# A change to a kernel

A Trainium2 kernel in Tile. Each change is traced through the code before it is run; then its result is given, and at the end why.

## The inputs

From the reference program:

~~~python
D_MODEL = 1024
BATCH = 1
SEQ = 256
DEPTH = 2
CHUNK = 64
Q_BLOCK = 128
HEAD_DIM = 64
N_HEADS_SB = 8
N_HEADS_DIFF = 4
N_HEADS_CHUNK = D_MODEL // HEAD_DIM
D_SB = N_HEADS_SB * HEAD_DIM
D_DIFF = N_HEADS_DIFF * 2 * HEAD_DIM
D_MIX = D_SB + D_DIFF
D_IN_EVEN = 3 * D_SB + 3 * D_DIFF
ROPE_THETA = 500000.0
ROT_DIM = HEAD_DIM // 4
LEFT_CHUNKS = 8
BAND = (LEFT_CHUNKS + 1) * CHUNK
REL_CLIP = 128
N_REL = 2 * REL_CLIP + 1
D_FF_DENSE = 2816
N_EXPERTS = 8
TOP_K = 2
D_FF_EXPERT = 3584
RMS_EPS = 1e-6
N_EVEN = (DEPTH + 1) // 2
N_ODD = DEPTH // 2
kernel_name = 'hybrid_stickbreak_diff_chunkband_moe_trunk'
F32 = jnp.float32
~~~

The reference program's inputs, by name, type and shape:

~~~text
x: float32 [1, 256, 1024]
positions: int32 [1, 256]
ev_attn_norm: float32 [1, 1024]
ev_w_in: float32 [1, 1024, 3072]
ev_q_norm: float32 [1, 64]
ev_k_norm: float32 [1, 64]
ev_lambda_q1: float32 [1, 64]
ev_lambda_k1: float32 [1, 64]
ev_lambda_q2: float32 [1, 64]
ev_lambda_k2: float32 [1, 64]
ev_subln: float32 [1, 128]
ev_w_out: float32 [1, 1024, 1024]
ev_ffn_norm: float32 [1, 1024]
ev_w_gate: float32 [1, 1024, 2816]
ev_w_up: float32 [1, 1024, 2816]
ev_w_down: float32 [1, 2816, 1024]
od_attn_norm: float32 [1, 1024]
od_w_qkv: float32 [1, 1024, 3072]
od_q_norm: float32 [1, 64]
od_k_norm: float32 [1, 64]
od_rel_bias: float32 [1, 16, 257]
od_w_out: float32 [1, 1024, 1024]
od_ffn_norm: float32 [1, 1024]
od_router: float32 [1, 1024, 8]
od_we_gate: float32 [1, 8, 1024, 3584]
od_we_up: float32 [1, 8, 1024, 3584]
od_we_down: float32 [1, 8, 3584, 1024]
~~~

## The kernel

This version passes the check below. Parts that the changes do not touch are left out, as marked.

~~~python
import math
from collections import deque
from contextlib import ExitStack, contextmanager
import concourse.bass as bass
import concourse.tile as tile
from concourse import mybir
from concourse._compat import with_exitstack
F32 = mybir.dt.float32
F32R = mybir.dt.float32r
BF = mybir.dt.bfloat16
I32 = mybir.dt.int32
U32 = mybir.dt.uint32
AF = mybir.ActivationFunctionType
OP = mybir.AluOpType
AX = mybir.AxisListType
EngineType = mybir.EngineType
P = 128
D = 1024
S = 256
T = S // P
KB = D // P
HD = 64
N_DF = 4
FFD = 2816
NE = 8
# ... lines 26 to 33 left out
C_GA0, C_GF0, C_GA1, C_GF1, C_HG, C_DG, C_FREQ, C_RG, C_LAM, C_SUB, C_END = 0, 8, 16, 24, 32, 34, 36, 44, 76, 332, 460
RAW_A, RAW_B, SPLIT = 7, 6, 5
MAIN, OV = 64, 32
GROUPS = P // OV
CAP = MAIN + OV
@with_exitstack
def kernel_body(ctx: ExitStack, tc: tile.TileContext, A: dict, out: bass.AP):
    nc = tc.nc
    consts = ctx.enter_context(tc.tile_pool(name="consts", bufs=1))
    raws = ctx.enter_context(tc.tile_pool(name="raws", bufs=RAW_A))
    wsp = ctx.enter_context(tc.tile_pool(name="wsp", bufs=SPLIT))
    sm = ctx.enter_context(tc.tile_pool(name="sm", bufs=2))
    wide = ctx.enter_context(tc.tile_pool(name="wide", bufs=1))
    psm = ctx.enter_context(tc.tile_pool(name="psm", bufs=2, space=bass.MemoryType.PSUM))
    def mm(o, lhsT, rhs, start, stop):
        nc.tensor.matmul(o, lhsT, rhs, start=start, stop=stop, skip_group_check=True)
# ... lines 50 to 57 left out
    ring = deque([(raws, "raw")] * RAW_A)
    once = set()
# ... lines 60 to 67 left out
    def load_cols(segs, pieces=1):
        raw = []
# ... lines 70 to 80 left out
    def load_rows(w, r0, nr, pieces=1):
        raw = []
# ... lines 83 to 91 left out
        raw = []
# ... lines 93 to 100 left out
    class Blocks:
        def __init__(self, raw):
            self.raw = raw
            self.parts = {}
# ... lines 105 to 121 left out
    class Feed:
        def __init__(self, loads):
            self.loads, self.raw, self.parts, self.at = iter(loads), [], [], 0
        def fill(self, n):
            while len(self.parts) <= n:
                if not self.raw:
                    load, step = next(self.loads, (None, 0))
# ... lines 129 to 136 left out
        def take(self, ahead=SPLIT - 1):
            self.fill(self.at + ahead)
            self.at += 1
            return self.parts[self.at - 1]
    COMPUTE = (EngineType.PE, EngineType.Activation, EngineType.DVE)
    @contextmanager
    def in_order():
        bb = nc.cur_bb
        before = bb.bb.instructions[-1] if bb.bb.instructions else None
# ... lines 146 to 149 left out
        last = {}
        for i in traced[start:]:
            branch = "Conditional" in type(i).__name__
            for engine in COMPUTE if branch else (i.engine,):
                if engine not in COMPUTE:
                    continue
                if engine in last:
                    tc.add_manual_dep(i, last[engine], mybir.DependencyInfo(
# ... lines 158 to 166 left out
    cst = consts.tile([P, C_LAM], F32, name="cst")
# ... lines 168 to 171 left out
    first = [raw_tile() for _ in range(2)]
# ... lines 173 to 186 left out
    ident = consts.tile([P, P], F32, name="ident")
    nc.gpsimd.memset(ident, 1.0)
    nc.gpsimd.affine_select(ident, ident, pattern=[[1, P]], compare_op=OP.is_equal, fill=0.0,
                            base=0, channel_multiplier=-1)
    def rstd_of(ss, n, w, scale=1.0, name="ry"):
# ... lines 192 to 196 left out
        nc.scalar.activation(y, u, AF.Exp, scale=-0.5)
# ... lines 198 to 205 left out
    class Norm:
        def __init__(self, gcol):
            self.hT = [wide.tile([P, KB, S], F32R, name="hT" + s) for s in "hl"]
            self.ss = sm.tile([P, T, 2], F32, name="xss")
            self.gcol = gcol
        def turn(self, kbs):
            for k in kbs[::2]:
                pt = bank("tr").rearrange("p (b s) -> p b s", b=2)
# ... lines 214 to 219 left out
                for b in range(2):
                    last = nc.vector.scalar_tensor_tensor(self.hT[1][:, k + b], pt[:, b], g[b],
                                                          self.hT[0][:, k + b].bitcast(F32), op0=OP.mult, op1=OP.subtract)
            return last.ins
        def squares(self, h, pool, tag, bufs=1):
# ... lines 225 to 227 left out
        def rstd(self):
            ss = sm.tile([P, T], F32, name="xs")
            nc.vector.tensor_tensor(ss, self.ss[:, :, 0], self.ss[:, :, 1], op=OP.add)
            self.rx = rstd_of(ss, D, T, name="rx")
        def __getitem__(self, i):
            t, kb = i
            return self.hT[0][:, kb, t * P:(t + 1) * P], self.hT[1][:, kb, t * P:(t + 1) * P]
    def trans_split(src, nkb, parts):
        for kb in range(0, nkb, 2):
            pt = bank("tr").rearrange("p (b s) -> p b s", b=2)
# ... lines 238 to 241 left out
    def trans_keep(src, dst, scale):
        for b in range(0, 4, 2):
            pt = bank("tr").rearrange("p (b s) -> p b s", b=2)
# ... lines 245 to 249 left out
    def products(norm, wb, plan=None, tag="mm"):
        o = [bank(tag) for _ in range(T)]
        for step in plan or [(t, range(KB)) for t in range(T)]:
            if callable(step):
                step()
            else:
                t, kbs = step
# ... lines 257 to 275 left out
        norm = norm()
# ... lines 277 to 283 left out
    def oT_tiles():
        return [wide.tile([P, KB, S], F32R, name="oT" + s) for s in "hl"]
# ... lines 286 to 288 left out
    with ExitStack() as ph:
        act = ph.enter_context(tc.tile_pool(name="act0", bufs=1, reuse_waits="tile"))
        norm = Norm(C_GA0)
# ... lines 292 to 308 left out
        def head_squares(o):
            ss = sm.tile([P, T, 8], F32, name="hss")
# ... lines 311 to 335 left out
        def diff_scores(hh):
# ... lines 337 to 349 left out
            for m in range(2):
# ... lines 351 to 354 left out
                for t, (a, w) in enumerate(SEG):
                    nc.scalar.activation(e[:, m, a:a + w], zs[m][:, a:a + w], AF.Exp, bias=mx[:, m, t:t + 1],
                                         scale=rm[:, t:t + 1], accum_out=sums[:, m, t:t + 1])
# ... lines 358 to 363 left out
            pt = bank("tr")
# ... lines 365 to 416 left out
        with in_order():
# ... lines 418 to 427 left out
            one = [range(b, b + 1) for b in range(2)]
# ... lines 429 to 440 left out
        nc.gpsimd.affine_select(smask, smask, pattern=[[1, P]], compare_op=OP.is_gt, fill=NEG, base=0,
                                channel_multiplier=-1)
        part = act.tile([P, 2, P], F32, name="part")
        nc.gpsimd.memset(part, -1.0)
        nc.gpsimd.affine_select(part[:, 0], part[:, 0], pattern=[[-1, P]], compare_op=OP.is_ge, fill=0.0, base=0,
                                channel_multiplier=1)
        both = act.tile([P, 2, P], F32R, name="both")
        nc.gpsimd.tensor_copy(both, part)
        suf, negones = both[:, 0], both[:, 1]
        identb = act.tile([P, P], BF, name="identb")
        nc.gpsimd.tensor_copy(identb, ident)
        late = act.tile([P, C_END - C_LAM], F32, name="late")
        nc.sync.dma_start(late, A["small"][:, C_LAM:])
        with tc.issue_after(turned[0]):
# ... lines 455 to 457 left out
            for t in range(T):
                nc.vector.tensor_scalar(ang[:, t, :], cst[:, C_FREQ:C_FREQ + 8], posf[:, t:t + 1], None, op0=OP.mult)
# ... lines 460 to 462 left out
            for nm, sh in (("cos", 0.25), ("sin", 0.0)):
# ... lines 464 to 466 left out
                nc.vector.tensor_scalar(kf, ang, 1.0 / (2.0 * math.pi), sh, op0=OP.mult, op1=OP.add)
                nc.vector.tensor_copy(ki, kf)
                nc.vector.tensor_copy(kf, ki)
                nc.vector.scalar_tensor_tensor(r, kf, -C1, ang, op0=OP.mult, op1=OP.add)
                nc.vector.scalar_tensor_tensor(r, kf, -C2, r, op0=OP.mult, op1=OP.add)
                if sh:
# ... lines 473 to 478 left out
        for m in range(2):
            for i, (nm, half) in enumerate((("cos", 0), ("sin", 1), ("cos", 1), ("sin", 0))):
                g = C_RG + m * ROT + half * 8
                nc.vector.tensor_tensor(rot[:, m, i], cs[nm], cst[:, None, g:g + 8].to_broadcast([P, T, 8]), op=OP.mult)
        dg = act.tile([P, 2], F32, name="dg")
        nc.vector.tensor_scalar(dg[:, 0:1], cst[:, C_DG:C_DG + 1], SCALE, None, op0=OP.mult)
        nc.vector.tensor_copy(dg[:, 1:2], cst[:, C_DG + 1:C_DG + 2])
# ... lines 486 to 519 left out
        acc = [[bank("mm") for _ in range(T)], [bank("za") for _ in range(T)]]
# ... lines 521 to 525 left out
        norm = last_rows(acc, four(oT, 0), Blocks(load_rows(w_out, 0, 4)), 4, lambda: Norm(C_GF0), (act, "sq"))
    with ExitStack() as ph:
        act = ph.enter_context(tc.tile_pool(name="act1", bufs=1, reuse_waits="tile"))
        wg, wu, wd = A["ev_w_gate"][0], A["ev_w_up"][0], A["ev_w_down"][0]
        acc = [[bank("za" if h else "zb") for t in range(T)] for h in range(2)]
        chunks = [(0, 256)] + [(c, 512) for c in range(256, FFD, 512)]
        def gate_up(c0, n, plan=None):
            a = act.tile([P, T, 512], F32, name="a", bufs=2)
# ... lines 534 to 542 left out
            for t in range(T):
                nc.scalar.activation(a[:, t, :n], g[t][:, :n], AF.Silu, scale=norm.rx[:, t:t + 1])
# ... lines 545 to 547 left out
            for t in range(T):
                nc.vector.scalar_tensor_tensor(a[:, t, :n], us[t], norm.rx[:, t:t + 1], a[:, t, :n],
                                               op0=OP.mult, op1=OP.mult)
            aT = [act.tile([P, 4, S], F32R, name="aT" + s, bufs=2) for s in "hl"]
# ... lines 552 to 554 left out
        for c0, n in chunks:
# ... lines 556 to 563 left out
        norm = last_rows(acc, pend[2], Blocks(load_rows(wd, pend[0], 4)), 4, lambda: Norm(C_GA1), (act, "a", 2))
    w_qkv, w_out = A["od_w_qkv"][0], A["od_w_out"][0]
    oT = oT_tiles()
    with ExitStack() as ph:
        act = ph.enter_context(tc.tile_pool(name="act2", bufs=1, reuse_waits="tile"))
        hg = act.tile([P, 2], F32, name="hg")
        nc.vector.tensor_scalar(hg[:, 0:1], cst[:, C_HG:C_HG + 1], SCALE, None, op0=OP.mult)
        nc.vector.tensor_copy(hg[:, 1:2], cst[:, C_HG + 1:C_HG + 2])
        rel = A["rel"]
        wr = act.tile([P, KB, NE], F32, name="wr")
        nc.scalar.dma_start(wr, A["router"])
        split_from(wr16[:, :, 0:NE], wr16[:, :, NE:], wr)
        def band_scores(pr, qT, kT, rq):
            hp = pr % 4
            rb = act.tile([P, 2, S], F32, name="rb", bufs=2)
            nc.gpsimd.dma_start(rb, bass.AP(tensor=rel.tensor, offset=rel.offset + 2 * pr * REL_W + 1,
                                            ap=[[1, P], [REL_W, 2], [1, S]]))
            nc.gpsimd.memset(rb[0:64, :, 0:64], NEG)
            zs = [ztile() for _ in range(2)]
            for j in range(2):
                ps = slice(j * HD, j * HD + HD)
                mm(zs[j][:, 0:P], qT[ps, hp, 0:P], kT[ps, hp, 0:P], True, False)
            for j in range(2):
                ps = slice(j * HD, j * HD + HD)
                mm(zs[j][:, P:384], qT[ps, hp, P:S], kT[ps, hp, :], False, True)
            e = act.tile([P, 2, 384], F32, name="e", bufs=2)
            mx = sm.tile([P, 2, T], F32, name="mx", bufs=4)
            sums = sm.tile([P, 2, T], F32, name="sums", bufs=4)
            eTs = []
            for j in range(2):
                for t, (a, w) in enumerate(SEG):
                    nc.vector.scalar_tensor_tensor(e[:, j, a:a + w], zs[j][:, a:a + w], rq[:, t, 2 * hp + j:2 * hp + j + 1],
                                                   rb[:, j, w - 1::-1], op0=OP.mult, op1=OP.add)
                    nc.vector.tensor_reduce(mx[:, j, t:t + 1], e[:, j, a:a + w], axis=AX.X, op=OP.max, negate=True)
                for t, (a, w) in enumerate(SEG):
# ... lines 599 to 601 left out
                for t, (a, w) in enumerate(SEG):
                    nc.vector.tensor_scalar(e[:, j, a:a + w], e[:, j, a:a + w], sums[:, j, t:t + 1], None, op0=OP.mult)
                pt = bank("tr")
                for b in range(3):
                    nc.tensor.transpose(pt[:, b * P:(b + 1) * P], e[:, j, b * P:(b + 1) * P], ident)
                eT = act.tile([P, 384], F32, name="eT", bufs=8)
                nc.scalar.activation(eT, pt[:, :384], AF.Copy)
                eTs.append(eT)
            return eTs
        def band_out(pr, eTs, v):
            hp = pr % 4
            ov = bank("tr")
            cs = [slice((2 * hp + j) * HD, (2 * hp + j + 1) * HD) for j in range(2)]
            for j in range(2):
                mm(ov[j * HD:(j + 1) * HD, 0:S], v[:, 0, cs[j]], eTs[j][:, 0:S], True, False)
            for j in range(2):
                mm(ov[j * HD:(j + 1) * HD, P:S], v[:, 1, cs[j]], eTs[j][:, S:384], False, True)
            split_from(oT[0][:, pr], oT[1][:, pr], ov[:, :S])
        QT, KT, RQ, V, E = {}, {}, {}, {}, {}
        def qk(half, plan=None):
            n8 = act.tile([P, 2, T, 512], F32, name="qkn", tag="n8")
            QT[half] = act.tile([P, 4, S], F32, name="qT")
            KT[half] = act.tile([P, 4, S], F32, name="kT")
# ... lines 625 to 631 left out
            o = products(norm, Blocks(load_cols([(w_qkv, D + half * 512, 512)])))
# ... lines 633 to 635 left out
            nc.vector.tensor_tensor(k4, k4, r.rearrange("p (t h) -> p t h", t=T)[:, :, :, None]
                                    .to_broadcast([P, T, 8, HD]), op=OP.mult)
# ... lines 638 to 640 left out
        def vv(half):
            V[half] = act.tile([P, T, 512], F32, name="v")
            keep(products(norm, Blocks(load_cols([(w_qkv, 2 * D + half * 512, 512)]))), V[half])
# ... lines 644 to 659 left out
        acc = [[bank("mm") for _ in range(T)], [bank("za") for _ in range(T)]]
# ... lines 661 to 667 left out
    eg, eu, ed = A["od_we_gate"][0], A["od_we_up"][0], A["od_we_down"][0]
    class Chunk:
        def __init__(self, e, c0, n, i):
            self.e, self.c0, self.n, self.i = e, c0, n, i
            self.last = c0 + n == FFE
    def order():
        found = []
        for e in range(0, NE, 2):
            at, num = [0, 0], [0, 0]
            for j, n in (((0, 512), (0, 1024), (1, 1536), (0, 2048), (1, 2048)) if e == 0 else ((0, 1536), (1, 2048), (0, 2048), (1, 1024), (1, 512)) if e == NE - 2 else ((0, 1536), (1, 1536), (0, 2048), (1, 2048))):
                found.append(Chunk(e + j, at[j], n, num[j]))
                at[j] += n
                num[j] += 1
# ... lines 681 to 686 stand in the diff
        nk = max(1, 2048 // n)
        def load():
            r = piece()[:, 0:nk * n].rearrange("p (k c) -> p k c", c=n)
            nc.sync.dma_start(r, w[k * P:(k + nk) * P, c0:c0 + n].rearrange("(kb p) c -> p kb c", p=P))
            return r
        return load
    def rows_piece(w, r0):
        def load():
            r = piece().rearrange("p (j c) -> p j c", j=2)
# ... lines 696 to 708 stand in the diff
        yield from downs(chunks[-1])
    class Pieces:
        def __init__(self, loads, skip=0):
            self.loads, self.tiles = iter(loads), deque()
            for _ in range(skip):
                next(self.loads)
        def more(self, n):
            for _ in range(n):
                load = next(self.loads, None)
                if load:
                    self.tiles.append(load())
        def take(self, n):
            return [self.tiles.popleft() for _ in range(n)]
    with ExitStack() as ph:
        act = ph.enter_context(tc.tile_pool(name="act3", bufs=1, reuse_waits="tile"))
        rawb = ph.enter_context(tc.tile_pool(name="rawb", bufs=RAW_B, reuse_waits="tile"))
        iota8 = act.tile([P, 8], F32, name="iota8")
# ... lines 726 to 732 stand in the diff
                                channel_multiplier=-1)
        nc.gpsimd.memset(ones, 1.0)
        quarter = act.tile([P, 2], F32, name="quarter")
# ... lines 736 to 741 stand in the diff
        pos = act.tile([P, T, NE], F32, name="pos")
# ... lines 743 to 768 stand in the diff
            h = n // 2
            return [(b, min(512, h - b)) for b in range(0, h, 512)]
        def over_width(n):
# ... lines 772 to 785 stand in the diff
                    to, cols = o[k * OV:(k + 1) * OV, 0:w], r[:, k * w:(k + 1) * w]
# ... lines 787 to 793 stand in the diff
                n = min(512, w - b)
                for i in range(n // P):
                    c, j = b + i // 2 * 256, i % 2
                    nc.tensor.transpose(pt[:, i * P:(i + 1) * P], a[:, c + j:c + 2 * P - 1 + j:2], ident)
                nc.scalar.activation(dst[:, b:b + n], pt[:, 0:n], AF.Copy)
        def turn_128(a, w, dst):
            for b in range(0, w, 2 * P):
                pt = banks(1)[0]
                n = min(2 * P, w - b) // P * 2
                for i in range(n):
                    c = b + i // 2 * P + i % 2
                    for h in range(2):
                        mm(pt[h * 64:(h + 1) * 64, i * P:(i + 1) * P], a[:, c:c + P - i % 2:2], ident, True, True)
                for h in range(2):
                    ps = slice(h * 64, (h + 1) * 64)
                    nc.scalar.activation(dst[ps, b:b + n * 64].rearrange("p (i g s) -> p i g s", i=n, g=2),
                                         pt[ps, 0:n * P].rearrange("p (i g q s) -> p i g q s", i=n, g=2, q=2)[:, :, :, h],
                                         AF.Copy)
        def blocks(i0, tiles, w, m):
            found = []
            for i, r in enumerate(tiles, i0):
                for j in range(2):
                    found.append((2 * i + j, r[:, j], (i % (w // 256) * 2 + j) * P + i // (w // 256) * m))
            return found
        def main_down(y, aT, i0, tiles, n, start, stop):
            for f, r, at in blocks(i0, tiles, n // 2, MAIN):
                for k in range(2):
                    mm(y[k * MAIN:(k + 1) * MAIN], aT[:, at:at + MAIN], r[:, k * 512:(k + 1) * 512],
                       start and f == 0, stop and f == n // P - 1)
        def over_down(y, aT, i0, tiles, n, start, stop):
            for f, r, at in blocks(i0, tiles, 256 if by_128(n) else over_width(n), OV):
                if by_128(n):
                    at = ((f // 4 * 2 + f % 2) * 2 + f // 2 % 2) * OV
                for k in range(GROUPS):
                    mm(y[k * OV:(k + 1) * OV, 0:256], aT[:, at:at + OV], r[:, k * 256:(k + 1) * 256],
                       start and f == 0, stop and f == n // P - 1)
        def sums():
            yx = act.tile([P, T, D], F32, name="yx")
            for t in range(T):
                nc.scalar.activation(yx[:, t], x[:, t], AF.Copy)
            room = wide.tile([P, 2, 1024], F32R, name="oTl")
            return (yx, room[:, 0].rearrange("p (i c) -> p i c", i=2),
                    room[:, 1, 0:2 * T * P].rearrange("p (e t s) -> p e t s", e=2, t=T),
# ... lines 837 to 852 stand in the diff
            def turn_over(self):
                pt = banks(1)[0][:, 0:T * P].rearrange("p (t s) -> p t s", t=T)
                with arm(self.rv):
                    self.turned(pt, OV, slice(MAIN, CAP))
                    for r in range(2):
                        nc.scalar.activation(total[3][:, r], pt, AF.Copy, scale=quarter[:, r:r + 1])
            def add_to(self, t, h, o):
                s = slice(h * 512, h * 512 + 512)
                yx = total[0][:, t, s]
                nc.vector.scalar_tensor_tensor(yx, o, comb[:, t, self.e:self.e + 1], yx, op0=OP.mult, op1=OP.add)
            def split(self):
                split_from(total[1][:, 0], total[1][:, 1], self.y)
            def split_over(self, yy):
                split_from(yy[:, 0], yy[:, 1], self.yo[:, 0:256])
            def main_sums(self, os, t, stop):
                for i in range(2):
                    for k in range(2):
                        ps = slice(k * MAIN, (k + 1) * MAIN)
                        mm(os[k], self.dT[ps, t], total[1][ps, i], i == 0, stop and i == 1)
            def over_sums(self, os, yy, start):
                for t in range(T):
                    for r in range(2):
                        for i in range(2):
                            for h in range(2):
                                ps = slice(h * P // 2, (h + 1) * P // 2)
                                mm(os[t][h][:, r * 256:(r + 1) * 256], total[3][ps, r, t], yy[ps, i], start and i == 0,
                                   i == 1)
            def add(self, t):
                os = banks(2)
# ... lines 882 to 884 left out
            def add_over(self, yy):
                self.split_over(yy)
                os = [banks(2) for _ in range(T)]
# ... lines 888 to 891 left out
            def finish(self, over):
                yy = split_room()
                self.split()
                with arm(self.rv):
                    over()
                    self.split_over(yy)
                os = [banks(2) for _ in range(T)]
                for t in range(T):
                    self.main_sums(os[t], t, self.rv is not None)
                with arm(self.rv):
                    self.over_sums(os, yy, False)
                for t in range(T):
                    for k in range(2):
                        self.add_to(t, k, os[t][k])
                        s = slice(k * 512, k * 512 + 512)
                        nc.sync.dma_start(out[t * P:(t + 1) * P, s], total[0][:, t, s])
        def split_room():
            pool, tag = ring[0]
            ring.rotate(-1)
            return pool.tile([P, 2, 2, 512], F32R, name=tag)[:, 0, :, 0:256]
        @contextmanager
        def arm(rv):
            if rv is None:
                yield
                return
            with tc.If(rv > MAIN):
                with in_order():
# ... lines 919 to 926 stand in the diff
            return found
        def activate(a, os, n, us=None):
            for o, (c, w) in zip(os, parts(n)):
                if us:
# ... lines 931 to 939 stand in the diff
                turn(turned.pop()[:, 0:n], n, aTs[0][i % 2])
            def turn_over(i):
                n = chunks[i].n
                (turn_128 if by_128(n) else turn)(ao, over_width(n), aTs[1][i % 2])
            def down(i, turns=None):
                q = chunks[i]
                x, cuts = found[q.e], spans(q.n // 256)
                for p, (i0, m) in enumerate(cuts):
                    dn = feed.take(m)
                    final = q.last and p == len(cuts) - 1
                    main_down(x.y, aTs[0][i % 2], i0, dn, q.n, q.i == 0, q.last)
                    def over():
                        over_down(x.yo, aTs[1][i % 2], i0, dn, q.n, q.i == 0, q.last)
                    if turns and not p:
                        turn_main(turns)
                    if final and i == len(chunks) - 1:
                        x.finish(over)
# ... lines 957 to 959 left out
                        yy = act.tile([P, 2, 512], F32R, name="a")[:, :, 0:256]
                    same = turns and not p and chunks[turns].e == q.e
                    with arm(x.rv):
                        over()
                        if same:
                            turn_over(turns)
                        if final:
                            x.add_over(yy)
                    if turns and not p and not same:
                        with arm(found[chunks[turns].e].rv):
                            turn_over(turns)
# ... lines 971 to 982 stand in the diff
                            mid[2]()
# ... lines 984 to 990 stand in the diff
            for i, q in enumerate(chunks):
                x, n = found[q.e], q.n
                done = first and not i
                before = ready.pop() if ready else None
                m = len(parts(n))
                ow = over_width(n)
                part = ao[:, 0:ow]
                def gate():
                    turned.insert(0, act.tile([P, 1024], F32, name="a"))
                    activate(turned[0], g, n)
                if done:
                    turned.append(act.tile([P, 1024], F32, name="a"))
                else:
                    g = banks(m)
# ... lines 1005 to 1010 stand in the diff
                    a = turned[0]
                    if done:
                        g = banks(1)
                        first(g[0], 0)
                        nc.scalar.activation(a[:, 0:n // 2], g[0][:, 0:n // 2], AF.Copy)
                    activate(a, u, n, True)
                def up_over():
                    if done:
                        go = banks(1)[0]
                        first(go, 1)
                        nc.scalar.activation(part, go[:, 0:ow], AF.Copy)
# ... lines 1022 to 1045 stand in the diff
            end = [ring.pop() for _ in range(2)]
            ring.extend([(rawb, "rawb")] * RAW_B)
            ring.extend(end)
            yield lambda: load_cols([(eg[0], 0, 512)]), 2
        feed = Feed(loads())
        rooms = []
        flow = ExitStack()
        flow.enter_context(in_order())
        aT = four(oT, 1)
        def out_rows(h, f):
            for t in range(T):
                ts = slice(t * P, (t + 1) * P)
                mm3(acc[h][t], (aT[0][:, f, ts], aT[1][:, f, ts]), w2[f][h], False, f == 3)
        w2 = []
        for f in range(4):
# ... lines 1061 to 1066 stand in the diff
        pieces = Pieces(pieces_of(), 2)
        pieces.more(RAW_A + RAW_B - 2)
        feed.fill(5)
        out_rows(1, 1)
        norm.turn(LOW)
        feed.fill(6)
        out_rows(1, 2)
        out_rows(1, 3)
        norm.squares(0, act, "a")
# ... lines 1076 to 1081 stand in the diff
                for kb in kbs:
                    mm(pz, wr16[:, kb], norm.hT[j][:, kb], kb == 0 and j == 0, kb == KB - 1 and j == 1)
        g = [bank("mm") for _ in range(T)]
        wg = []
        def gate(t, p):
            if len(wg) <= p:
                wg.append(feed.take(0))
            for i in range(2):
                kb = 2 * p + i
                mm3(g[t], norm[t, kb], wg[p][i], kb == 0, kb == KB - 1)
        logits(LOW)
        gate(0, 0)
# ... lines 1094 to 1098 left out
        zT = act.tile([P, 512], F32, name="a")[0:2 * NE, 0:S]
        nc.vector.tensor_copy(zT, pz)
        gate(1, 1)
        pl = bank("zb")[:, :T * NE].rearrange("p (t e) -> p t e", t=T)
        for t in range(T):
            for i in range(2):
                mm(pl[:, t], zT[:, t * P:(t + 1) * P], ident[0:2 * NE, i * NE:(i + 1) * NE], i == 0, i == 1)
        gate(0, 2)
        m8 = act.tile([P, T, 8], F32, name="m8")
        i8 = act.tile([P, T, 8], U32, name="i8")
        if8 = act.tile([P, T, 8], F32, name="if8")
        for t in range(T):
            nc.vector.max(out=m8[:, t], in_=pl[:, t])
        for t in range(T):
            nc.vector.max_index(out=i8[:, t], in_max=m8[:, t], in_values=pl[:, t])
        nc.vector.tensor_copy(if8, i8)
        oh = act.tile([P, T, 2, 8], F32, name="oh")
        for t in range(T):
            nc.vector.tensor_tensor(oh[:, t], iota8[:, None, :].to_broadcast([P, 2, 8]),
                                    if8[:, t, 0:2, None].to_broadcast([P, 2, 8]), op=OP.is_equal)
        selb = act.tile([P, T, NE], BF, name="selb")
        nc.vector.tensor_tensor(selb, oh[:, :, 0], oh[:, :, 1], op=OP.add)
        nc.vector.tensor_tensor(sel, oh[:, :, 0], oh[:, :, 1], op=OP.add)
# ... lines 1122 to 1127 stand in the diff
        mm(pp[:, 0], tri, selb[:, 0], True, True)
        mm(pp[:, 1], tri, selb[:, 1], True, False)
        mm(pp[:, 1], ones, selb[:, 0], False, True)
        mm(pp[:, 2], ones, selb[:, 0], True, False)
        mm(pp[:, 2], ones, selb[:, 1], False, True)
        gate(1, 2)
        gate(0, 3)
        nc.vector.tensor_copy(pos, pp[:, 0:T])
# ... lines 1136 to 1142 stand in the diff
        nc.vector.tensor_copy(most, mo)
        for t in range(T):
            nc.scalar.activation(gt[:, t, 1:2], gt[:, t, 0:1], AF.Exp, scale=norm.rx[:, t:t + 1])
        act_set("silu_and_others")
# ... lines 1147 to 1155 stand in the diff
        for t in range(T):
            nc.vector.tensor_scalar(comb[:, t], oh[:, t, 0], gt[:, t, 2:3], None, op0=OP.mult)
            nc.vector.scalar_tensor_tensor(comb[:, t], oh[:, t, 1], gt[:, t, 3:4], comb[:, t], op0=OP.mult, op1=OP.add)
        st2 = wide.tile([P, 2, 1024], F32, name="hTh")
        aTs = [[st2[:, i] for i in range(2)], [sh[:, i] for i in range(2)]]
        rooms.append(act.tile([P, KB, CAP], F32, name="xg"))
# ... lines 1162 to 1169 stand in the diff
            w, n, ss = (OV, GROUPS, slice(MAIN, CAP)) if g else (MAIN, 2, slice(0, MAIN))
# ... lines 1171 to 1193 stand in the diff
    import numpy as np
    import concourse.bacc as _bacc
    import concourse.tile as _tile
    from concourse.bass_utils import run_bass_kernel_spmd as _run
    nc = _bacc.Bacc("TRN2", target_bir_lowering=False, num_devices=1)
    one = {n: np.asarray(a)[0] for n, a in inputs.items()}
    arrays = {n: np.ascontiguousarray(inputs[n]) for n in _BIG}
    arrays["x"] = np.ascontiguousarray(one["x"])
    arrays["positions"] = np.ascontiguousarray(one["positions"].reshape(T, P).T)
    arrays["router"] = np.ascontiguousarray(one["od_router"].reshape(KB, P, NE).transpose(1, 0, 2))
    arrays["rel"] = np.pad(one["od_rel_bias"], ((0, 0), (0, REL_W - one["od_rel_bias"].shape[1])), mode="edge")
    def every(row):
        return np.broadcast_to(row, (P, row.shape[0]))
    freq = np.power(THETA, -np.arange(0, ROT, 2) / ROT).astype(np.float32)
    arrays["small"] = np.ascontiguousarray(np.concatenate(
        [one[n].reshape(KB, P).T for n in ("ev_attn_norm", "ev_ffn_norm", "od_attn_norm", "od_ffn_norm")]
        + [np.tile(one[n], 2)[:, None] for n in ("od_q_norm", "od_k_norm")]
        + [np.tile(np.concatenate([np.ones(ROT, np.float32), one[n][ROT:]]), 2)[:, None]
           for n in ("ev_q_norm", "ev_k_norm")]
        + [every(freq)] + [every(one[n][:ROT]) for n in ("ev_q_norm", "ev_k_norm")]
        + [every(one[n]) for n in ("ev_lambda_q1", "ev_lambda_k1", "ev_lambda_q2", "ev_lambda_k2", "ev_subln")],
        axis=1))
# ... lines 1216 to 1218 left out
    out = nc.dram_tensor("out_0", (S, D), F32, kind="ExternalOutput").ap()
# ... lines 1220 to 1222 left out
    return r.results[0]["out_0"].reshape(1, S, D)
~~~

## The check

Each version is built for the chip and then run in the instruction-level simulator with its race detector on. The run must end, and the outputs must be finite and agree with the reference within bounds. A version can fail by a data race, a semaphore race, a deadlock, NaN or inf, wrong values, a read of memory that it has not written, or a refusal by the build. The simulator fills memory that was never written with NaN and refuses most reads of bytes that still belong to an earlier tile. Tile gives a tile its slot at its first write; tiles of one tag take their slots in the order in which the code first writes them, while other ready work may be reordered; a deadlock over slots is found when the kernel is built.

## Change 1, to the kernel above

~~~diff
--- before.py
+++ after.py
@@ -681,6 +681,11 @@
             assert at == [FFE, FFE]
         return found
     chunks = order()
+    def starts(i):
+        q = chunks[i + 1] if i + 1 < len(chunks) else None
+        return [] if not q or q.i or q.e % 2 else [q.e, q.e + 1]
+    def spans(n):
+        return [(i, min(4, n - i)) for i in range(0, n, 4)]
     def piece():
         return raw_tile().rearrange("p a b -> p (a b)")
     def cols_piece(w, c0, n, k):
@@ -696,13 +701,24 @@
             nc.sync.dma_start(r, w[r0:r0 + 2 * P, :].rearrange("(p j) c -> p j c", j=2))
             return r
         return load
+    def brought(es):
+        def load():
+            r = piece()
+            for j, e in enumerate(es):
+                nc.gpsimd.indirect_dma_start(out=r[0:CAP, j * D:(j + 1) * D], out_offset=None, in_=stored[:, :],
+                                             in_offset=bass.IndirectOffsetOnAxis(ap=lists[e][0][0:CAP, 0:1], axis=0))
+            return r
+        return load
     def pieces_of():
         def downs(q):
             for r in range(q.c0, q.c0 + q.n, 2 * P):
                 yield rows_piece(ed[q.e], r)
-        for q, before in zip(chunks, [None] + chunks):
-            for w in (eg[q.e], eu[q.e]):
-                for k in range(0, KB, max(1, 2048 // q.n)):
+        for i, (q, before) in enumerate(zip(chunks, [None] + chunks)):
+            nk = max(1, 2048 // q.n)
+            for up, w in enumerate((eg[q.e], eu[q.e])):
+                for k in range(0, KB, nk):
+                    if up and starts(i) and k == spans(KB // nk)[-1][0] * nk:
+                        yield brought(starts(i))
                     yield cols_piece(w, q.c0, q.n, k)
             if before:
                 yield from downs(before)
@@ -726,7 +742,7 @@
         nc.gpsimd.iota(iota8, pattern=[[1, 8]], base=0, channel_multiplier=0, allow_small_or_imprecise_dtypes=True)
         slots = act.tile([P, CAP], F32, name="slots")
         nc.gpsimd.iota(slots, pattern=[[1, CAP]], base=0, channel_multiplier=0, allow_small_or_imprecise_dtypes=True)
-        both = act.tile([P, 2, P], BF, name="both", tag="disp", bufs=2)
+        both = act.tile([P, 2, P], BF, name="both", tag="disp")
         tri, ones = both[:, 0], both[:, 1]
         nc.gpsimd.memset(tri, 1.0)
         nc.gpsimd.affine_select(tri, tri, pattern=[[1, P]], compare_op=OP.is_gt, fill=0.0, base=0,
@@ -736,6 +752,9 @@
         nc.gpsimd.memset(quarter, 0.0)
         for k in range(GROUPS):
             nc.gpsimd.memset(quarter[k * OV:(k + 1) * OV, k % 2:k % 2 + 1], 1.0)
+        token = act.tile([P, T, 2], F32, name="token")
+        nc.gpsimd.iota(token[:, :, 0], pattern=[[P, T]], base=0, channel_multiplier=1,
+                       allow_small_or_imprecise_dtypes=True)
         comb = act.tile([P, T, NE], F32, name="comb")
         sel = act.tile([P, T, NE], F32, name="sel")
         selx = act.tile([P, T, NE], F32, name="selx")
@@ -743,26 +762,38 @@
         count = act.tile([P, NE], I32, name="count")
         most = act.tile([P, 1], I32, name="most")
         aos = act.tile([P, 512], F32, name="aos")
-        def dispatch(e):
-            dt = act.tile([P, T, CAP], F32, name="disp", bufs=2)
-            dx = act.tile([P, T, CAP], F32, name="dispx")
-            for o, value in ((dx, selx), (dt, sel)):
+        def one_hot(o, e, value):
+            for t in range(T):
+                nc.vector.tensor_scalar(o[:, t], slots, pos[:, t, e:e + 1], value[:, t, e:e + 1], op0=OP.is_equal,
+                                        op1=OP.mult)
+            return o
+        def hot(e):
+            return one_hot(act.tile([P, T, CAP], F32, name="disp"), e, sel)
+        def scaled(xg, o, k):
+            nc.vector.tensor_tensor(xg[:, k:k + 4], o[:, :, 0:CAP],
+                                    cst[:, C_GF1 + k:C_GF1 + k + 4, None].to_broadcast([P, 4, CAP]), op=OP.mult)
+        def gather(dx, xg, k):
+            o = banks(1)[0].rearrange("p (b s) -> p b s", b=4)
+            for b in range(4):
                 for t in range(T):
-                    nc.vector.tensor_scalar(o[:, t], slots, pos[:, t, e:e + 1], value[:, t, e:e + 1], op0=OP.is_equal,
-                                            op1=OP.mult)
-            return dt, dx
-        class Rows:
-            def __init__(self, e, room):
-                self.dt, self.dx = dispatch(e)
-                self.xg = room
-            def gather(self, kbs):
-                o = banks(1)[0].rearrange("p (b s) -> p b s", b=4)
-                for b, kb in enumerate(kbs):
-                    for t in range(T):
-                        mm(o[:, b, 0:CAP], x[:, t, kb * P:(kb + 1) * P], self.dx[:, t], t == 0, t == T - 1)
-                k = kbs[0]
-                nc.vector.tensor_tensor(self.xg[:, k:k + 4], o[:, :, 0:CAP],
-                                        cst[:, C_GF1 + k:C_GF1 + k + 4, None].to_broadcast([P, 4, CAP]), op=OP.mult)
+                    mm(o[:, b, 0:CAP], x[:, t, (k + b) * P:(k + b + 1) * P], dx[:, t], t == 0, t == T - 1)
+            scaled(xg, o, k)
+        def list_of(es, hots):
+            o = banks(1)[0][:, 0:2 * len(es)].rearrange("p (e v) -> p e v", v=2)
+            for j, d in enumerate(hots):
+                for t in range(T):
+                    mm(o[0:CAP, j], d[:, t], token[:, t], t == 0, t == T - 1)
+            for j, e in enumerate(es):
+                nc.vector.tensor_copy(lists[e][0][0:CAP], o[0:CAP, j, 0:1])
+                nc.vector.tensor_copy(lists[e][1][0:CAP], o[0:CAP, j, 1:2])
+        def gather_first(e, when=range(2)):
+            if 0 in when:
+                dxs.append(one_hot(act.tile([P, T, CAP], F32, name="dispx"), e, selx))
+            if 1 in when:
+                dx = dxs.pop()
+                gather(dx, rooms[e], 0)
+                gather(dx, rooms[e], 4)
+        dxs = []
         def rows_in(tiles):
             return [r[:, i] for r in tiles for i in range(r.shape[1])]
         def parts(n):
@@ -772,14 +803,14 @@
             return n // GROUPS
         def by_128(n):
             return n % (2 * 512) != 0
-        def main_cols(o, rows, tiles, n, kb0):
+        def main_cols(o, xg, tiles, n, kb0):
             for b, (c, w) in zip(o, parts(n)):
                 for kb, r in enumerate(rows_in(tiles), kb0):
                     for k in range(2):
                         at = k * n // 2 + c
-                        mm(b[k * MAIN:(k + 1) * MAIN, 0:w], rows.xg[:, kb, 0:MAIN], r[:, at:at + w],
+                        mm(b[k * MAIN:(k + 1) * MAIN, 0:w], xg[:, kb, 0:MAIN], r[:, at:at + w],
                            kb == 0, kb == KB - 1)
-        def over_cols(o, rows, tiles, n, kb0):
+        def over_cols(o, xg, tiles, n, kb0):
             w = over_width(n)
             for kb, r in enumerate(rows_in(tiles), kb0):
                 for k in range(GROUPS):
@@ -787,7 +818,7 @@
                     if by_128(n):
                         to = to.rearrange("p (s c) -> p s c", c=P)
                         cols = r.rearrange("p (s c) -> p s c", c=512)[:, :, k * P:(k + 1) * P]
-                    mm(to, rows.xg[:, kb, MAIN:CAP], cols, kb == 0, kb == KB - 1)
+                    mm(to, xg[:, kb, MAIN:CAP], cols, kb == 0, kb == KB - 1)
         def turn(a, w, dst):
             for b in range(0, w, 512):
                 pt = banks(1)[0]
@@ -837,16 +868,21 @@
                     room[:, 1, 2 * T * P:4 * T * P].rearrange("p (r t s) -> p r t s", r=2, t=T))
         class Expert:
             def __init__(self, e, rv):
-                self.e, self.rv = e, rv
-                self.y, self.yo = ys[e % 2], yos[e % 2]
-            def room(self):
-                self.rows = Rows(self.e, rooms[self.e % 2])
+                self.e, self.rv, self.dt = e, rv, None
+                self.y, self.yo, self.xg = ys[e % 2], yos[e % 2], rooms[e % 2]
+            def rows_from(self, r):
+                for k in (0, 4):
+                    pt = banks(1)[0].rearrange("p (b s) -> p b s", b=4)
+                    for b in range(4):
+                        nc.tensor.transpose(pt[:, b, 0:CAP], r[0:CAP, (k + b) * P:(k + b + 1) * P], ident[0:CAP, 0:CAP])
+                    scaled(self.xg, pt, k)
             def turned(self, o, n, ss):
                 for t in range(T):
                     for k in range(0, P, n):
-                        mm(o[k:k + n, t], self.rows.dt[:, t, ss], ident, True, True)
+                        mm(o[k:k + n, t], self.dt[:, t, ss], ident, True, True)
             def turn(self):
                 self.dT = total[2][:, self.e % 2]
+                self.dt = self.dt or hot(self.e)
                 pt = banks(1)[0][:, 0:T * P].rearrange("p (t s) -> p t s", t=T)
                 self.turned(pt, MAIN, slice(0, MAIN))
                 nc.scalar.activation(self.dT, pt, AF.Copy)
@@ -919,8 +955,6 @@
                     yield
         total = []
         at = [0]
-        def spans(n):
-            return [(i, min(4, n - i)) for i in range(0, n, 4)]
         def banks(n, use=True):
             found = [spin[(at[0] + i) % len(spin)] for i in range(n)]
             at[0] += n * use
@@ -931,9 +965,9 @@
                     nc.vector.tensor_tensor(a[:, c:c + w], o[:, 0:w], a[:, c:c + w], op=OP.mult)
                 else:
                     nc.scalar.activation(a[:, c:c + w], o[:, 0:w], AF.Silu)
-        def experts(rows, feed, first, rvs):
+        def experts(dt, feed, first, rvs, lists_in=None):
             found = [Expert(e, rvs[e] if rvs else None) for e in range(NE)]
-            found[0].rows = rows
+            found[0].dt, late = dt, []
             ao, turned, ready = aos, [], []
             def turn_main(i):
                 n = chunks[i].n // 2
@@ -971,12 +1005,14 @@
                     feed.more(m)
                 if q.last:
                     ready.append(x)
-            def cols(x, main, over, n, mid=None, end=None):
+            def cols(x, main, over, n, mid=None, end=None, early=None):
                 cuts = spans(KB // max(1, 2048 // n))
                 nk = max(1, 2048 // n)
                 for p, (i0, m) in enumerate(cuts):
+                    if early and p == len(cuts) - 1:
+                        early()
                     tiles = feed.take(m)
-                    main_cols(main, x.rows, tiles, n, i0 * nk)
+                    main_cols(main, x.xg, tiles, n, i0 * nk)
                     if mid and not p:
                         mid[0]()
                         with arm(mid[1]):
@@ -984,7 +1020,7 @@
                     if p == len(cuts) - 1:
                         end[0]()
                     with arm(x.rv):
-                        over_cols(over, x.rows, tiles, n, i0 * nk)
+                        over_cols(over, x.xg, tiles, n, i0 * nk)
                         if p == len(cuts) - 1:
                             end[1]()
                     feed.more(m)
@@ -1005,6 +1041,8 @@
                     go = banks(1)[0]
                     mid = (lambda: turn_main(0), found[0].rv, lambda: turn_over(0)) if i == 1 else None
                     cols(x, g, go, n, mid, (gate, lambda: nc.scalar.activation(part, go[:, 0:ow], AF.Silu)))
+                if late:
+                    late.pop().turn_over()
                 if before:
                     before.add(0)
                 def up():
@@ -1022,24 +1060,34 @@
                     nc.vector.tensor_tensor(part, uo[:, 0:ow], part, op=OP.mult)
                 u = banks(m)
                 uo = banks(1)[0]
-                cols(x, u, uo, n, None, (up, up_over))
+                es, rows = starts(i), []
+                def scale_rows():
+                    rows.extend(feed.take(1))
+                    for j, e in enumerate(es):
+                        r = rows[0][0:CAP, j * D:(j + 1) * D]
+                        nc.scalar.activation(r, r, AF.Copy, scale=lists[e][1][0:CAP])
+                cols(x, u, uo, n, None, (up, up_over), scale_rows if es else None)
+                for j, e in enumerate(es):
+                    found[e].rows_from(rows[0][:, j * D:(j + 1) * D])
+                if es:
+                    feed.more(1)
                 if before:
                     before.add(1)
+                if i == 1 and lists_in:
+                    lists_in()
                 if q.last:
                     if not total:
                         total.extend(sums())
                     x.turn()
-                to = chunks[i + 1] if i + 1 < len(chunks) else None
-                nxt = found[to.e] if to and to.i == 0 else None
-                if nxt:
-                    nxt.room()
+                    late.append(x)
+                one = i + 1 < len(chunks) and chunks[i + 1].e == 1 and not chunks[i + 1].i
+                if one:
+                    gather_first(1, [0])
                 if i:
                     down(i - 1, i)
-                if q.last:
-                    x.turn_over()
-                if nxt:
-                    nxt.rows.gather(range(0, 4))
-                    nxt.rows.gather(range(4, 8))
+                if one:
+                    gather_first(1, [1])
+            late.pop().turn_over()
             down(len(chunks) - 1)
         def loads():
             yield lambda: load_rows(w_out, 512, 4), 2
@@ -1061,6 +1109,12 @@
             w2.append(feed.take(1))
             out_rows(0, f)
         residual(acc, 0)
+        lists = [[act.tile([P, 1], U32, name=f"to{e}"), act.tile([P, 1], F32, name=f"rs{e}")] for e in range(NE)]
+        stored = ph.enter_context(tc.tile_pool(name="rows", bufs=1, space=bass.MemoryType.DRAM)).tile(
+            [S, D], F32, name="stored")
+        def store(h):
+            s = slice(h * 512, h * 512 + 512)
+            nc.sync.dma_start(stored[:, s].rearrange("(t p) c -> p t c", p=P), x[:, :, s])
         norm = Norm(C_GF1)
         out_rows(1, 0)
         feed.fill(4)
@@ -1076,6 +1130,8 @@
         residual(acc, 1)
         feed.fill(7)
         pieces.more(2)
+        for h in range(2):
+            store(h)
         pz = psm.tile([2 * NE, S], F32, name="zb")
         def logits(kbs):
             for j in range(2):
@@ -1122,6 +1178,7 @@
         gt = act.tile([P, T, 4], F32, name="gt")
         nc.vector.tensor_tensor(gt[:, :, 0], m8[:, :, 1], m8[:, :, 0], op=OP.subtract)
         norm.rstd()
+        nc.vector.tensor_copy(token[:, :, 1], norm.rx)
         for t in range(T):
             nc.vector.tensor_scalar(selx[:, t], sel[:, t], norm.rx[:, t:t + 1], None, op0=OP.mult)
         pp = bank("zb")[:, :(T + 1) * NE].rearrange("p (t e) -> p t e", t=T + 1)
@@ -1136,7 +1193,8 @@
         st = wide.tile([P, 2, 1024], F32, name="oTh")
         rooms.append(st[:, 1, 0:KB * CAP].rearrange("p (k s) -> p k s", s=CAP))
         spin = [bank("tr") for _ in range(2)]
-        rows = Rows(0, rooms[0])
+        dx = one_hot(act.tile([P, T, CAP], F32, name="dispx"), 0, selx)
+        dt0 = hot(0)
         nc.vector.tensor_copy(count, pp[:, T])
         mo = act.tile([P, 1], F32, name="mo")
         nc.vector.tensor_reduce(mo, pp[:, T], axis=AX.X, op=OP.max)
@@ -1147,9 +1205,9 @@
         sh = st[:, 0].rearrange("p (t c) -> p t c", t=T)
         nc.scalar.activation(sh[:, 0], g[0], AF.Silu, scale=norm.rx[:, 0:1])
         gate(1, 3)
-        rows.gather(range(0, 4))
+        gather(dx, rooms[0], 0)
         nc.scalar.activation(sh[:, 1], g[1], AF.Silu, scale=norm.rx[:, 1:2])
-        rows.gather(range(4, 8))
+        gather(dx, rooms[0], 4)
         nc.vector.tensor_scalar(gt[:, :, 2:3], gt[:, :, 1:2], 1.0, None, op0=OP.add)
         nc.vector.reciprocal(gt[:, :, 2:3], gt[:, :, 2:3])
         nc.vector.tensor_tensor(gt[:, :, 3:4], gt[:, :, 1:2], gt[:, :, 2:3], op=OP.mult)
@@ -1162,8 +1220,8 @@
         spin.extend(bank("mm") for _ in range(2))
         ys = [bank("za") for _ in range(2)]
         yos = [bank("zb") for _ in range(2)]
-        later = [(wsp, "w")] * SPLIT + [(wide, "hTl")] + [(act, "yx"), (wide, "oTl")]
-        once.update(tag for _, tag in [(act, "yx"), (wide, "oTl")])
+        later = [(wsp, "w")] * SPLIT + [(wide, "hTl")] + [(act, "yx")]
+        once.update(["yx", "oTl"])
         ring.extendleft(reversed(later))
         pieces.more(len(later))
         def first(o, g):
@@ -1171,23 +1229,30 @@
             h = 512 // n
             for t in range(T):
                 for k in range(n):
-                    mm(o[k * w:(k + 1) * w, 0:h], rows0.dt[:, t, ss], sh[:, t, k * h:(k + 1) * h],
+                    mm(o[k * w:(k + 1) * w, 0:h], dt0[:, t, ss], sh[:, t, k * h:(k + 1) * h],
                        t == 0, t == T - 1)
-        rows0 = rows
+        def lists_in():
+            hots = wide.tile([P, 2, 1024], F32, name="oTl").rearrange("p a b -> p (a b)")
+            hots = hots[:, 0:(NE - 2) * T * CAP].rearrange("p (e t s) -> p e t s", e=NE - 2, t=T)
+            for e in range(2, NE):
+                one_hot(hots[:, e - 2], e, sel)
+            list_of(range(2, NE), [hots[:, e] for e in range(NE - 2)])
+            ring.append((wide, "oTl"))
+            pieces.more(1)
         rvs = [nc.values_load(count[0:1, e:e + 1], min_val=0, max_val=S) for e in range(NE)]
-        experts(rows, pieces, first, rvs)
+        experts(dt0, pieces, first, rvs, lists_in)
         flow.close()
         rv = nc.values_load(most[0:1, 0:1], min_val=0, max_val=S)
         for done in range(CAP, S, CAP):
             with tc.If(rv > done):
                 nc.vector.tensor_scalar(pos, pos, -float(CAP), None, op0=OP.add)
                 with in_order():
-                    rows = Rows(0, rooms[0])
-                    rows.gather(range(0, 4))
-                    rows.gather(range(4, 8))
+                    gather_first(0)
+                    for e in range(2, NE):
+                        list_of([e], [hot(e)])
                     pieces = Pieces(pieces_of())
                     pieces.more(len(ring))
-                    experts(rows, pieces, None, None)
+                    experts(hot(0), pieces, None, None)
 _BIG = ("ev_w_in", "ev_w_out", "ev_w_gate", "ev_w_up", "ev_w_down", "od_w_qkv", "od_w_out",
         "od_we_gate", "od_we_up", "od_we_down")
 def kernel(**inputs):
~~~

### Trace

1. The diff, hunk by hunk.
 - `starts` and `spans` are added or moved.
 - `brought` is a new ring piece filled by indirect DMA from DRAM `stored` through `lists[e][0]`; `pieces_of` yields it.
 - Tag "disp" loses `bufs=2`; `token` is new.
 - `Rows` gives way to `one_hot`, `hot`, `scaled`, `gather`, `list_of` and `gather_first`.
 - `main_cols` and `over_cols` take `xg`. `Expert` gets `dt`, `xg` and `rows_from`.
 - `cols` gets `early`. The chunk loop gets `scale_rows`, `rows_from`, `lists_in` and `late`.
 - `lists`, `stored` and `store` are added; `token[:, :, 1]` is filled.
 - Expert 0 is gathered through `dx` and `dt0`.
 - `later` loses `(wide, "oTl")`, and `lists_in` writes "oTl" and then appends it to the ring.
 - The `done` rounds rebuild the lists.

2. Are the lists and rows defined for empty slots? `list_of` multiplies one-hot columns [128, 96] by `token` [128, 2], accumulating over two t with start and stop. An unused slot gets index 0 and scale 0, so it fetches row 0 times 0. Indices stay between 0 and 255. `token[:, :, 0]` is written by iota and `token[:, :, 1]` by the copy of `norm.rx`. PSUM is read by VectorE, which the Trainium skill's PSUM page permits. The operands are sound.

3. Does `stored` hold the rows before the fetch? `store(h)` follows `residual(acc, 1)`, and `brought` reads through `stored[:, :]` on the same tile, so the dependency is tracked. Closed.

4. Does the queue position of `brought` match its take? `starts(4)` is [2, 3]. Chunk 4 has n = 2048, `nk` = 1 and `spans(8)` = [(0,4),(4,4)], so the piece comes before k = 4 of the up half. `cols` calls `early()` at p = 1, before `feed.take(4)`. Pairs 4 and 6 are preceded by 2048-wide chunks too. These agree.

5. Can `brought` be queued before its list is written? The pieces ahead of it number 4 + (8+2) + (16+4) + (16+6) + 12 = 68, two of them skipped. `lists_in` runs at i = 1 with about 30 loaded. Closed.

6. Does `feed.more(4)` at the end of `cols` block on the `brought` slot? That load waits for the transposes in `rows_from`, which follow on PE without needing that load. It only delays.

7. Where does "oTl" enter the ring, and when is its piece consumed? Slots before experts: the ring is 7 raw + 6 rawb = 13, as `pieces.more(RAW_A + RAW_B - 2)` and `pieces.more(2)` confirm. `later` = 5 "w" + "hTl" + "yx" = 7, put on the left and loaded by `pieces.more(7)`. "yx" is in `once`. The body of `raw_tile` is left out; `split_room` prints the rule `ring[0]`, then `rotate(-1)`, and `once` must drop a tag after use, since "yx" and "oTl" are later held by `sums()`. So experts starts with 20 pieces queued and 19 ring slots.

8. Consumption up to `lists_in`. Chunk 0 (512, `done`) takes only its up half, 2 pieces. Chunk 1 (1024) takes 4 + 4. Ten are consumed and ten reloaded, so ring[0] is the slot holding piece 11. Then `ring.append((wide, "oTl"))` puts "oTl" last, behind 19 slots, and `pieces.more(1)` loads reload 11 into ring[0], not into "oTl". Reloads 11 to 29 use the 19 older slots; reload 30 is the first to land in "oTl". With 20 initial pieces, reload 30 is consumption 50.

9. When does `sums()` want "oTl"? `wide` has `bufs=1`, and `room = wide.tile([P, 2, 1024], F32R, name="oTl")` is first written by `x.turn()` at i = 3, the last chunk of expert 0. Consumed by then: 10, plus `down(0)` 2, chunk 2 gate and up 16, `down(1)` 4, chunk 3 gate and up 16, making 48. Pieces 49 to 54 are the six down pieces of chunk 2, taken by `down(2, 3)`, which the code writes after `x.turn()`. Piece 50 is among the first four.

10. Is reload 30 really written earlier than `room`? With the extra `more(1)`, reload 30 is issued with the `more` covering consumption 29, inside chunk 3's or chunk 2's stretch: consumption 28 ends chunk 2's columns, so 29 belongs to `down(1)`. That is before the `x.turn()` of i = 3. The slot therefore goes to piece 50 first, and `room` must wait for its release.

11. Can piece 50 be released while `x.turn()` waits? `nc.scalar.activation(self.dT, pt, AF.Copy)` is the first write of `room`. Piece 50 is read by `main_down` on PE, which could go ahead of ACT. It is also read by `over_down` in `with arm(x.rv)`, because `over` uses the same `dn`, and `rvs` is given in the first round. `in_order` makes a Conditional follow the last instruction of all three of `COMPUTE`, so that block stands behind the ACT copy into `self.dT`. The copy waits for the slot, the slot for `over_down`, `over_down` for the branch, and the branch for the copy. The cycle closes.

12. Could the count be off by enough to save it? The piece would have to be consumed by number 48. The widths 512, 1024, 1536, 2048 and the `nk` values give the counts above, and `ring.append` fixes the position at one full round. The "yx" piece, by contrast, is consumption 20, well before `sums()`.

13. Remaining places. `late` delays `turn_over` until after the next gate columns, and `dt` for experts 1 to 7 is made in `turn`; a "disp" slot that holds an expert's `dt` is reused after its own `turn_over`. `rows_from` writes `rooms[0]` and `rooms[1]` after the last columns of the older pair. No earlier fault appears there.

14. Forecast: the slot cycle on "oTl" does not hang on timing, since it follows from program order and one buffer, and it would be met while the kernel is scheduled. The remaining doubt is the unprinted body of `raw_tile`. A deadlock is expected.

Verdict before the run: it deadlocks (chance of passing: 12 in 100).

### Result

The version deadlocked.

~~~text
DeadlockException: Deadlock detected!
Tile oTl_4844 (needed by I-4849, InstActivation from kernel.py::888) is waiting for a slot of tag 'oTl' (without tag= or offset=, a tile's tag is its name) of pool 'wide' (bufs=1); all of that tag's slots are held by oTl_4657.
Tile raw_4839 (needed by I-4840, InstDMACopy from kernel.py::695) is waiting for a slot of tag 'raw' (without tag= or offset=, a tile's tag is its name) of pool 'raws' (bufs=7); all of that tag's slots are held by raw_4581, raw_4659, raw_4661, raw_4663, raw_4747, raw_4749, raw_4784.
Tile w_4921 (needed by I-4922, InstDMACopy from kernel.py::701) is waiting for a slot of tag 'w' (without tag= or offset=, a tile's tag is its name) of pool 'wsp' (bufs=5); all of that tag's slots are held by w_4698, w_4700, w_4702, w_4704, w_4743.
Tile hTl_4989 (needed by I-4990, InstDMACopy from kernel.py::701) is waiting for a slot of tag 'hTl' (without tag= or offset=, a tile's tag is its name) of pool 'wide' (bufs=1); all of that tag's slots are held by hTl_4745.
Tile rawb_5034 (needed by I-5035, InstDMACopy from kernel.py::695) is waiting for a slot of tag 'rawb' (without tag= or offset=, a tile's tag is its name) of pool 'rawb' (bufs=6); all of that tag's slots are held by rawb_4786, rawb_4788, rawb_4790, rawb_4828, rawb_4830, rawb_4837.
If the tiles on a line above must be live at the same time, raise bufs= for their tag or give some of them another tag.
  line 1285, in kernel: with _tile.TileContext(nc) as tc:
~~~

## Trying a fix

Steps 8 to 11 found it: oTl_4657 is the reloaded piece in the slot of `wide` (bufs=1), and oTl_4844, needed by the activation I-4849, is `room`. A repair can let an earlier piece use "oTl", by putting it at the left of the ring.

~~~diff
--- before.py
+++ after.py
@@ -1238,5 +1238,5 @@
                 one_hot(hots[:, e - 2], e, sel)
             list_of(range(2, NE), [hots[:, e] for e in range(NE - 2)])
-            ring.append((wide, "oTl"))
+            ring.appendleft((wide, "oTl"))
             pieces.more(1)
         rvs = [nc.values_load(count[0:1, e:e + 1], min_val=0, max_val=S) for e in range(NE)]
~~~

The load of `pieces.more(1)` now takes "oTl" at once as piece 31. With 10 consumed, `down(0)` reaches 12, chunk 2 reaches 28, and `down(1)` takes 29 to 32, all before `room` is written at i = 3. Later loads wait for slots two pieces ahead, as in the passing kernel. The left-out body of `raw_tile` likely drops a `once` tag from the left. The remaining doubt is a hidden second fault in the indirect loads or their values. Chance of passing: 80 in 100.

The patched version passed the check.

The run confirms that the slot cycle is gone and that no second fault trips the check; the patched version was not run on a chip. It does not confirm the left-out body of `raw_tile`, at which the forecast guessed. The patch cures the fault. It keeps the whole change. The load into "oTl" has to wait for the list matmuls that read `hots` in both versions; what differs is that it is now the load of piece 31 and not of piece 50.

## Why change 1 failed

A slot lent to the ring from a `bufs=1` tag must go to a piece whose readers can all run without waiting for the first write of the tile that takes the slot back. A piece consumed before that write in program order meets this here. Piece 50 did not, because `in_order` put the branch that holds its `over_down` after the write. Before the change, `(wide, "oTl")` ended `later`, which `extendleft` put at the left. It therefore took piece 21, consumed in chunk 2's columns, ahead of `room`.

On a chip. The build stops while the instructions are being ordered, so no program exists and nothing reaches a chip.

The trace in hindsight. Steps 8 to 11 decided the case and hold: the ring position, piece 50, the 48 consumptions, and the branch that must follow the ACT copy. Steps 7 and 14 rested on the left-out body of `raw_tile`, inferred from `split_room` and `once`, and both runs fit that inference. The patched version differs in one line, which settles that the position in the ring was the fault.

To carry over. When a slot is lent to a rotating ring and wanted back by a single-buffer tile, count which load lands in it, and check that no reader of that piece has to wait for the first write of the tile that reclaims it. An append and an appendleft differ by a full round.
